# Smaller per-pass expert capacity in the MoE routing, with the slot-index constant row adjusted to match

A Trainium2 kernel in raw Bass, reviewed for correctness before it was run.

## The reference

~~~python
import jax, jax.numpy as jnp
from jax import lax
import numpy as np
D_MODEL = 1024
BATCH = 1
SEQ = 256
DEPTH = 2
DEC_BATCH = 8
DEC_SEQ = 8
PAST_LEN = 1024
PAGE_SIZE = 128
N_A_LAYERS = DEPTH // 2
N_B_LAYERS = DEPTH - N_A_LAYERS
N_DENSE = (DEPTH + 1) // 2
N_MOE = DEPTH // 2
CHUNK = 128
N_GROUPS = 8
D_GATE = 2 * D_MODEL
N_HEADS = 8
Q_RANK = 3 * D_MODEL // 8
KV_RANK = D_MODEL // 4
D_NOPE = 128
D_ROPE = 64
D_V = 128
QBLOCK = 128
ROPE_THETA = 10000.0
D_FF = 2816
N_EXPERTS = 8
TOP_K = 2
EPS = 1e-6
ATTN_SCALE = (D_NOPE + D_ROPE) ** -0.5
kernel_name = 'yoco_chunk_gmlp_mla_moe_step'
def rmsnorm(x, g):
    xf = x.astype(jnp.float32)
    y = xf * lax.rsqrt(jnp.mean(xf * xf, axis=-1, keepdims=True) + EPS)
    return (y * g.astype(jnp.float32)).astype(x.dtype)
def rope(x, pos):
    half = D_ROPE // 2
    inv = ROPE_THETA ** (-jnp.arange(half, dtype=jnp.float32) / half)
    ang = pos.astype(jnp.float32)[:, None] * inv[None, :]
    shape = (ang.shape[0],) + (1,) * (x.ndim - 3) + (half,)
    cos = jnp.cos(ang).reshape(shape)
    sin = jnp.sin(ang).reshape(shape)
    xf = x.astype(jnp.float32)
    x1, x2 = xf[..., :half], xf[..., half:]
    return jnp.concatenate([x1 * cos - x2 * sin, x1 * sin + x2 * cos], axis=-1).astype(x.dtype)
def chunk_gmlp(x, norm_g, w_in, b_in, sgu_g, w_s, b_s, w_out, b_out):
    bsz, s, _ = x.shape
    L = min(s, CHUNK)
    h = rmsnorm(x, norm_g)
    z = jax.nn.gelu(h @ w_in + b_in)
    u, v = z[..., :D_GATE], z[..., D_GATE:]
    v = rmsnorm(v, sgu_g)
    vg = v.reshape(bsz, s // L, L, N_GROUPS, D_GATE // N_GROUPS)
    w = w_s[:, :L, :L] * jnp.tril(jnp.ones((L, L), w_s.dtype))
    mix = jnp.einsum('gij,bnjgc->bnigc', w, vg) + b_s[:, :L].T[None, None, :, :, None]
    out = (u * mix.reshape(bsz, s, D_GATE)) @ w_out + b_out
    return out, v
def dense_swiglu(h, wg, wu, wd):
    return (jax.nn.silu(h @ wg) * (h @ wu)) @ wd
def moe_swiglu(h, w_router, wg, wu, wd):
    shp = h.shape
    t = h.reshape(-1, D_MODEL)
    probs = jax.nn.softmax((t @ w_router).astype(jnp.float32), axis=-1)
    top_p, top_i = lax.top_k(probs, TOP_K)
    top_p = top_p / jnp.sum(top_p, axis=-1, keepdims=True)
    gates = jnp.sum(jax.nn.one_hot(top_i, N_EXPERTS, dtype=jnp.float32) * top_p[..., None], axis=-2)
    gates = gates.astype(h.dtype)
    def expert(acc, xs):
        wg_e, wu_e, wd_e, g_e = xs
        y = (jax.nn.silu(t @ wg_e) * (t @ wu_e)) @ wd_e
        return acc + g_e[:, None] * y, None
    out, _ = lax.scan(expert, jnp.zeros_like(t), (wg, wu, wd, gates.T))
    return out.reshape(shp)
def channel_mixer(x, layer, p):
    h = rmsnorm(x, p['f_norm_g'][layer])
    i = layer // 2
    if layer % 2 == 0:
        return dense_swiglu(h, p['d_w_gate'][i], p['d_w_up'][i], p['d_w_down'][i])
    return moe_swiglu(h, p['m_w_router'][i], p['m_w_gate'][i], p['m_w_up'][i], p['m_w_down'][i])
def shared_key_side(x, pos, kv_norm_g, w_dkv, kv_lat_g, w_kr, kr_g):
    h = rmsnorm(x, kv_norm_g)
    c = rmsnorm(h @ w_dkv, kv_lat_g)
    kr = rope(rmsnorm(h @ w_kr, kr_g), pos)
    return c, kr
def key_rms_scale(c, w_uk):
    k = jnp.einsum('tr,rhd->thd', c, w_uk).astype(jnp.float32)
    return lax.rsqrt(jnp.mean(k * k, axis=-1) + EPS)
def mla_attend_block(q_abs, q_rope, qpos, c, kr, r, kpos):
    s = (jnp.einsum('bqhr,bkr->bhqk', q_abs, c).astype(jnp.float32) * jnp.swapaxes(r, 1, 2)[:, :, None, :]
         + jnp.einsum('bqhd,bkd->bhqk', q_rope, kr).astype(jnp.float32))
    s = jnp.where(kpos[None, :] <= qpos[:, None], s * ATTN_SCALE, -jnp.inf)
    prob = jax.nn.softmax(s, axis=-1).astype(c.dtype)
    return jnp.einsum('bhqk,bkr->bqhr', prob, c)
def mla_attend(q_abs, q_rope, qpos, c, kr, r, kpos):
    bsz, q_len = q_abs.shape[:2]
    L = min(q_len, QBLOCK)
    nb = q_len // L
    def split(a):
        return jnp.swapaxes(a.reshape((bsz, nb, L) + a.shape[2:]), 0, 1)
    o = lax.map(lambda blk: mla_attend_block(blk[0], blk[1], blk[2], c, kr, r, kpos),
                (split(q_abs), split(q_rope), qpos.reshape(nb, L)))
    return jnp.swapaxes(o, 0, 1).reshape(bsz, q_len, N_HEADS, KV_RANK)
def mla_mixer(x, pos, c, kr, r, kpos, norm_g, w_dq, q_lat_g, w_uq, qn_g, qr_g, w_o, kn_g, w_uk, w_uv):
    bsz, s, _ = x.shape
    h = rmsnorm(x, norm_g)
    cq = rmsnorm(h @ w_dq, q_lat_g)
    q = jnp.einsum('bsr,rhd->bshd', cq, w_uq)
    qn = rmsnorm(q[..., :D_NOPE], qn_g)
    qr = rope(rmsnorm(q[..., D_NOPE:], qr_g), pos)
    q_abs = jnp.einsum('bshd,rhd->bshr', qn * kn_g, w_uk)
    o_lat = mla_attend(q_abs, qr, pos, c, kr, r, kpos)
    o = jnp.einsum('bshr,rhd->bshd', o_lat, w_uv)
    return o.reshape(bsz, s, N_HEADS * D_V) @ w_o
def trunk(x, pos, past_c, past_kr, p):
    v_rows = []
    c_new = kr_new = c_all = kr_all = r_all = kpos = None
    for layer in range(DEPTH):
        if layer < N_A_LAYERS:
            a = layer
            out, v = chunk_gmlp(x, p['a_norm_g'][a], p['a_w_in'][a], p['a_b_in'][a], p['a_sgu_g'][a],
                                p['a_w_s'][a], p['a_b_s'][a], p['a_w_out'][a], p['a_b_out'][a])
            x = x + out
            v_rows.append(v)
        else:
            if layer == N_A_LAYERS:
                c_new, kr_new = shared_key_side(x, pos, p['kv_norm_g'], p['w_dkv'], p['kv_lat_g'],
                                                p['w_kr'], p['kr_g'])
                if past_c is None:
                    c_all, kr_all, kpos = c_new, kr_new, pos
                else:
                    c_all = jnp.concatenate([past_c, c_new], axis=1)
                    kr_all = jnp.concatenate([past_kr, kr_new], axis=1)
                    kpos = jnp.arange(c_all.shape[1], dtype=jnp.int32)
                w_uk = p['w_uk']
                r_all = lax.map(lambda cb: key_rms_scale(cb, w_uk), c_all)
            b = layer - N_A_LAYERS
            x = x + mla_mixer(x, pos, c_all, kr_all, r_all, kpos, p['b_norm_g'][b], p['b_w_dq'][b],
                              p['b_q_lat_g'][b], p['b_w_uq'][b], p['b_qn_g'][b], p['b_qr_g'][b],
                              p['b_w_o'][b], p['kn_g'], p['w_uk'], p['w_uv'])
        x = x + channel_mixer(x, layer, p)
    return x, c_new, kr_new, jnp.stack(v_rows)
def setup_inputs(seed: int = 0) -> dict:
    key = jax.random.key(seed)
    ks = jax.random.split(key, 40)
    f32 = jnp.float32
    def nrm(k, shape, scale):
        return scale * jax.random.normal(k, shape, f32)
    def gain(k, shape):
        return 1.0 + 0.05 * jax.random.normal(k, shape, f32)
    n_pages = PAST_LEN // PAGE_SIZE
    n_pool = (5 * DEC_BATCH * n_pages) // 4
    perm = jax.random.permutation(ks[4], n_pool)[: DEC_BATCH * n_pages]
    page_table = perm.reshape(DEC_BATCH, n_pages).astype(jnp.int32)
    na, nb = N_A_LAYERS, N_B_LAYERS
    return {
        'x_prompt': nrm(ks[0], (BATCH, SEQ, D_MODEL), 1.0),
        'x_sample': nrm(ks[1], (DEC_BATCH, DEC_SEQ, D_MODEL), 1.0),
        'cache_latent': nrm(ks[2], (n_pool, PAGE_SIZE, KV_RANK), 1.0),
        'cache_krope': nrm(ks[3], (n_pool, PAGE_SIZE, D_ROPE), 1.0),
        'page_table': page_table,
        'a_norm_g': gain(ks[5], (na, D_MODEL)),
        'a_w_in': nrm(ks[6], (na, D_MODEL, 2 * D_GATE), D_MODEL ** -0.5),
        'a_b_in': nrm(ks[7], (na, 2 * D_GATE), 0.02),
        'a_sgu_g': gain(ks[8], (na, D_GATE)),
        'a_w_s': nrm(ks[9], (na, N_GROUPS, CHUNK, CHUNK), CHUNK ** -0.5),
        'a_b_s': 1.0 + nrm(ks[10], (na, N_GROUPS, CHUNK), 0.02),
        'a_w_out': nrm(ks[11], (na, D_GATE, D_MODEL), D_GATE ** -0.5),
        'a_b_out': nrm(ks[12], (na, D_MODEL), 0.02),
        'kv_norm_g': gain(ks[13], (D_MODEL,)),
        'w_dkv': nrm(ks[14], (D_MODEL, KV_RANK), D_MODEL ** -0.5),
        'kv_lat_g': gain(ks[15], (KV_RANK,)),
        'w_kr': nrm(ks[16], (D_MODEL, D_ROPE), D_MODEL ** -0.5),
        'kr_g': gain(ks[17], (D_ROPE,)),
        'kn_g': gain(ks[18], (D_NOPE,)),
        'w_uk': nrm(ks[19], (KV_RANK, N_HEADS, D_NOPE), KV_RANK ** -0.5),
        'w_uv': nrm(ks[20], (KV_RANK, N_HEADS, D_V), KV_RANK ** -0.5),
        'b_norm_g': gain(ks[21], (nb, D_MODEL)),
        'b_w_dq': nrm(ks[22], (nb, D_MODEL, Q_RANK), D_MODEL ** -0.5),
        'b_q_lat_g': gain(ks[23], (nb, Q_RANK)),
        'b_w_uq': nrm(ks[24], (nb, Q_RANK, N_HEADS, D_NOPE + D_ROPE), Q_RANK ** -0.5),
        'b_qn_g': gain(ks[25], (nb, D_NOPE)),
        'b_qr_g': gain(ks[26], (nb, D_ROPE)),
        'b_w_o': nrm(ks[27], (nb, N_HEADS * D_V, D_MODEL), (N_HEADS * D_V) ** -0.5),
        'f_norm_g': gain(ks[28], (DEPTH, D_MODEL)),
        'd_w_gate': nrm(ks[29], (N_DENSE, D_MODEL, D_FF), D_MODEL ** -0.5),
        'd_w_up': nrm(ks[30], (N_DENSE, D_MODEL, D_FF), D_MODEL ** -0.5),
        'd_w_down': nrm(ks[31], (N_DENSE, D_FF, D_MODEL), D_FF ** -0.5),
        'm_w_router': nrm(ks[32], (N_MOE, D_MODEL, N_EXPERTS), D_MODEL ** -0.5),
        'm_w_gate': nrm(ks[33], (N_MOE, N_EXPERTS, D_MODEL, D_FF), D_MODEL ** -0.5),
        'm_w_up': nrm(ks[34], (N_MOE, N_EXPERTS, D_MODEL, D_FF), D_MODEL ** -0.5),
        'm_w_down': nrm(ks[35], (N_MOE, N_EXPERTS, D_FF, D_MODEL), D_FF ** -0.5),
    }
def reference(x_prompt, x_sample, cache_latent, cache_krope, page_table,
              a_norm_g, a_w_in, a_b_in, a_sgu_g, a_w_s, a_b_s, a_w_out, a_b_out,
              kv_norm_g, w_dkv, kv_lat_g, w_kr, kr_g, kn_g, w_uk, w_uv,
              b_norm_g, b_w_dq, b_q_lat_g, b_w_uq, b_qn_g, b_qr_g, b_w_o,
              f_norm_g, d_w_gate, d_w_up, d_w_down, m_w_router, m_w_gate, m_w_up, m_w_down):
    p = {
        'a_norm_g': a_norm_g, 'a_w_in': a_w_in, 'a_b_in': a_b_in, 'a_sgu_g': a_sgu_g,
        'a_w_s': a_w_s, 'a_b_s': a_b_s, 'a_w_out': a_w_out, 'a_b_out': a_b_out,
        'kv_norm_g': kv_norm_g, 'w_dkv': w_dkv, 'kv_lat_g': kv_lat_g, 'w_kr': w_kr, 'kr_g': kr_g,
        'kn_g': kn_g, 'w_uk': w_uk, 'w_uv': w_uv,
        'b_norm_g': b_norm_g, 'b_w_dq': b_w_dq, 'b_q_lat_g': b_q_lat_g, 'b_w_uq': b_w_uq,
        'b_qn_g': b_qn_g, 'b_qr_g': b_qr_g, 'b_w_o': b_w_o,
        'f_norm_g': f_norm_g, 'd_w_gate': d_w_gate, 'd_w_up': d_w_up, 'd_w_down': d_w_down,
        'm_w_router': m_w_router, 'm_w_gate': m_w_gate, 'm_w_up': m_w_up, 'm_w_down': m_w_down,
    }
    pos_p = jnp.arange(x_prompt.shape[1], dtype=jnp.int32)
    y_p, lat_p, kr_p, _ = trunk(x_prompt, pos_p, None, None, p)
    n_seq, n_pages = page_table.shape
    past_len = n_pages * cache_latent.shape[1]
    past_c = cache_latent[page_table].reshape(n_seq, past_len, KV_RANK)
    past_kr = cache_krope[page_table].reshape(n_seq, past_len, D_ROPE)
    pos_s = past_len + jnp.arange(x_sample.shape[1], dtype=jnp.int32)
    y_s, lat_s, kr_s, v_s = trunk(x_sample, pos_s, past_c, past_kr, p)
    return (y_p, y_s, lat_p, kr_p, lat_s, kr_s, v_s)
_drawn_inputs = setup_inputs
def setup_inputs(seed=0):
    import zlib
    import numpy as np
    out = dict(_drawn_inputs(seed))
    spreads = {}
    factors = {'kn_g': 6.11, 'b_qn_g': 6.305, 'b_qr_g': 6.229}
    for name, (base, spread) in spreads.items():
        noise = np.random.default_rng([zlib.crc32(name.encode()), seed]).standard_normal(out[name].shape)
        drawn = base * np.exp(spread * noise) if base else spread * noise
        out[name] = __import__('jax').numpy.asarray(drawn.astype(out[name].dtype))
    for name, factor in factors.items():
        out[name] = (out[name] * factor).astype(out[name].dtype)
    return out
~~~

## The kernel before

This version passed the check below.

Parts that the change does not touch are left out, as marked.

~~~python
import concourse.bass as bass
from concourse import mybir
from contextlib import ExitStack
P = 128
D_MODEL, SEQ, DEC_BATCH, DEC_SEQ = 1024, 256, 8, 8
PAST_LEN, PAGE = 1024, 128
D_GATE, N_GROUPS, N_HEADS = 2048, 8, 8
Q_RANK, KV_RANK, D_NOPE, D_ROPE = 384, 256, 128, 64
D_FF, N_EXPERTS = 2816, 8
EPS = 1e-6
ATTN_SCALE = (D_NOPE + D_ROPE) ** -0.5
MASKED = -1e30
NT = 3
ROWS = [128, 128, DEC_BATCH * DEC_SEQ]
NTOK = sum(ROWS)
NSMP = ROWS[2]
KC = D_MODEL // P
N_PAGES = PAST_LEN // PAGE
FF_CH = D_FF // P
FF_BL = FF_CH // 2
NKEYS = PAST_LEN + NSMP
CAP = 128
MAX_EXTRA = 4
NITEM = N_EXPERTS + MAX_EXTRA
C_ID, C_TRIU, C_CAUS, C_BLK, C_REP, C_NEWM, C_IOTA = 0, 128, 256, 384, 448, 512, 1024
C_VALID, C_PRI, C_EIDX, C_COS, C_SIN = 1152, 1155, 1163, 1179, 1275
C_END = 1371
G_A, G_BU, G_F0, G_KV, G_B, G_QL, G_QN, G_KN, G_F1 = 0, 8, 24, 32, 40, 48, 51, 52, 53
G_END = 61
def tok(t):
    return slice(t * P, t * P + ROWS[t])
def yoco_step(nc, xp, xs_in, c_lat, c_kr, ptab, consts, cols, b_v, sgu_g, w_in, wsT, b_s, w_out, b_out,
              kv_lat_g, kr_g, qr_g, w_ckr, w_uk, w_ukT, w_uv, w_dq, w_uq, w_o, w_router,
              d_gu, d_down, m_gu, m_down, y_p, y_s, lat_p, kr_p, lat_s, kr_s, v_s):
    f32, i32 = mybir.dt.float32, mybir.dt.int32
    ALU, ACT, AX = mybir.AluOpType, mybir.ActivationFunctionType, mybir.AxisListType.X
    MUL, ADD, SUB = ALU.mult, ALU.add, ALU.subtract
    ctx = ExitStack()
    with ctx:
        def sb(name, shape, dt=f32):
            return ctx.enter_context(nc.sbuf_tensor(name, shape, dt))
        def sem(name):
            return ctx.enter_context(nc.semaphore(name))
        X = sb("X", [P, NT, D_MODEL])
        WSLOT, NW = 4096, 5
        W = sb("W", [P, NW * WSLOT])
        K = sb("K", [P, C_END])
        G = sb("G", [P, G_END])
        brow = sb("brow", [P, KV_RANK + 2 * D_ROPE])
        pages_i = sb("pages_i", [1, DEC_BATCH * N_PAGES], i32)
        st = sb("st", [P, 128])
        rs_m, rs_t = sb("rs_m", [P, 64]), sb("rs_t", [P, 64])
        ARENA = 107 * 256
        arena = sb("arena", [P, ARENA])
        def area(kb, *shape):
            at, n = int(kb * 256), 1
            for s in shape:
                n *= s
            assert at + n <= ARENA
            v = arena[:, at:at + n]
            if len(shape) == 2:
                return v.rearrange("p (a b) -> p a b", a=shape[0])
            if len(shape) == 3:
                return v.rearrange("p (a b c) -> p a b c", a=shape[0], b=shape[1])
            if len(shape) == 4:
                return v.rearrange("p (a b c d) -> p a b c d", a=shape[0], b=shape[1], c=shape[2])
            return v
        ident, triu, causal = K[:, C_ID:C_ID + P], K[:, C_TRIU:C_TRIU + P], K[:, C_CAUS:C_CAUS + P]
        iota = K[:, C_IOTA:C_IOTA + P]
        XS = area(60.5, NT, D_MODEL)
        hT = area(72.5, KC, NTOK)
        hbT = area(82.5, KC, NTOK)
        V = area(0, NT, D_GATE)
        uT = area(24, 16, NTOK)
        bv_bc = area(44, D_GATE)
        sgu_bc = area(52, D_GATE)
        vjunk = area(60.5, D_GATE)
        bs_raw = area(102.5, N_GROUPS, P)
        bs_bc = area(82.5, N_GROUPS, NTOK)
        ws = area(92.5, N_GROUPS, P)
        bout_bc = area(96.5, D_MODEL)
        ws_new = area(100.5, N_GROUPS, DEC_BATCH, DEC_SEQ)
        gtmp = area(102.5, 2, NTOK)
        wrep = area(105, N_GROUPS, DEC_SEQ)
        ffT = area(0, FF_CH, NTOK)
        sg = area(28, 2, NTOK)
        wuk = area(0, 2, N_HEADS * D_NOPE)
        wuv = area(8, 2, N_HEADS * P)
        Cn = area(16, NT, KV_RANK)
        KRn = area(19, NT, D_ROPE)
        cTn = area(20, 2, NTOK)
        krTn = area(22.5, NTOK)
        qrP = area(24, N_HEADS, SEQ)
        qrS = area(32, DEC_BATCH, N_HEADS, DEC_SEQ)
        qnT = area(34, N_HEADS, NTOK)
        wukT = area(44, N_HEADS, KV_RANK)
        cqs = area(52, NT, Q_RANK)
        cqT = area(56.5, 3, NTOK)
        Q = area(60.5, NT, N_HEADS, D_NOPE + D_ROPE)
        QR = area(78.5, NT, N_HEADS, D_ROPE)
        qjunk = area(84.5, N_HEADS, D_NOPE + D_ROPE)
        kjunk = area(102.5, N_HEADS, D_NOPE)
        krtmp = area(92.5, NT, D_ROPE)
        rope1, rope2 = area(94.5, N_HEADS, 32), area(95.5, N_HEADS, 32)
        krope1, krope2 = area(93.5, NT, 32), area(94, NT, 32)
        qaP = area(60.5, 2, N_HEADS, SEQ)
        Rb = area(76.5, N_HEADS, SEQ)
        qaS = area(88.5, DEC_BATCH, 2, N_HEADS * DEC_SEQ)
        OLTp = area(34, 2, N_HEADS, SEQ)
        sP = area(52, 2, SEQ)
        PTp = area(54, 2, 2, P)
        cT = area(34, 2, PAST_LEN)
        krT = area(42.25, PAST_LEN)
        S = area(46.35, NKEYS)
        stmp = area(52, NKEYS)
        Rs = area(56.25, NKEYS)
        RsN = area(23.75, NSMP)
        qab = area(25, 2, N_HEADS * DEC_SEQ)
        qrb = area(26, N_HEADS * DEC_SEQ)
        oT = area(60.5, N_HEADS, NTOK)
        sksb = area(74.5, N_PAGES, N_HEADS * DEC_SEQ)
        rnb = area(58, N_HEADS * DEC_SEQ)
        OLTs = area(70.5, DEC_BATCH, 2, N_HEADS, DEC_SEQ)
        Cpg = [area(92.5, N_PAGES, KV_RANK), area(76.5, N_PAGES, KV_RANK)]
        KRpg = [area(100.5, N_PAGES, D_ROPE), area(102.5, N_PAGES, D_ROPE)]
        PT = area(104.5, 9, N_HEADS * DEC_SEQ)
        sjunk = area(84.5, N_HEADS, D_NOPE)
        Sel = area(24, NT, P)
        SelT = area(26, NTOK)
        xgT = area(28, KC, P)
        gsil = area(32, 2, 256)
        hmul = area(34, 2, 256)
        hmT = area(36, 2, 2, P)
        yg = area(38, D_MODEL)
        gt = area(42, 24, 24)
        item_pos = area(45, NITEM, NT)
        item_gate = area(45.5, NITEM, NT)
        posc = area(46, NT)
        gatec = area(46.1, NT)
        gslot = area(46.2, 1)
        ones = area(50, P)
        wr = area(47, KC, N_EXPERTS)
        xtab = area(48, 8, 48)
        cnt_i = sb("cnt_i", [1, 1 + MAX_EXTRA], i32)
        SS, RSTD, SSV, RSV = 0, 4, 8, 12
        SCK, RCK = 16, 24
        SQL, RQL = 32, 36
        SKN = 40
        SQN, SQR = 64, 88
        PMX, PNM, PSUM_, PRC = 112, 114, 116, 118
        SMX, SNM, SSUM, SRC = 120, 121, 122, 123
        sks = sb("sks", [P, N_PAGES, N_HEADS])
        bank = [ctx.enter_context(nc.psum_tensor(f"bank{i}", [P, 512], f32)) for i in range(8)]
        s_const, s_x, s_rows, s_gm, s_mla, s_wr, s_pt = (sem(n) for n in (
            "const_loaded", "x_loaded", "rows_loaded", "gmlp_rows_loaded", "mla_weights_loaded",
            "router_loaded", "page_table_loaded"))
        w_ready = [sem(f"w_ready{i}") for i in range(NW)]
        w_used = sem("w_used")
        s_out, y_out = sem("keys_written"), sem("y_written")
        rnb_done = sem("new_key_rstd")
        s_zero = sem("zeroed")
        v_out = sem("v_rows_written")
        chain = sem("vector_chain")
        achain = sem("scalar_chain")
        x_ready = [sem(f"x_ready{i}") for i in range(5)]
        nsq = [sem(f"norm_squares{i}") for i in range(4)]
        nxs = [sem(f"norm_scaled{i}") for i in range(4)]
        ntr = [sem(f"norm_transposed{i}") for i in range(4)]
        nht = [sem(f"norm_evacuated{i}") for i in range(4)]
        (v_mm, v_biased, v_gelu, v_sq, v_norm, u_mm, u_done, rep_mm, ws_done, mix_mm, gu_done, gout_mm,
         g_mm, silu_done, up_mm, ff_done, dout_mm) = (sem(n) for n in (
             "v_mm", "v_biased", "v_gelu", "v_squares", "v_normed", "u_mm", "u_gelu", "ws_replicated",
             "ws_ready", "mix_mm", "gated", "gmlp_out_mm", "gate_mm", "silu_done", "up_mm", "ff_done",
             "dense_out_mm"))
        (ckr_mm, ckr_sq, c_new, kr_new, dq_mm, dq_sq, cq_scaled, cq_tr, cqT_done, ck_tr, ckT_done, kn_mm,
         kn_sq, kn_red, q_mm, q_copied, q_sq, q_scaled, qn_tr, qr_tr, qnT_done, qrT_done, qa_mm, qa_act, qa_dve,
         rb_mm, rb_done) = (sem(n) for n in (
             "ckr_mm", "ckr_squares", "c_new", "kr_new", "dq_mm", "dq_squares", "cq_scaled",
             "cq_transposed", "cqT_done", "ck_transposed", "ckT_done", "new_key_mm", "new_key_squares",
             "new_key_reduced", "q_mm", "q_copied", "q_squares", "q_scaled", "qn_transposed", "qr_transposed",
             "qnT_done", "qrT_done", "qabs_mm", "qabs_act", "qabs_dve", "r_spread", "r_copied"))
        (ps_mm, ps_max, ps_exp, ps_prob, pp_tr, pp_done, po_mm, po_done, oTp_mm, oTp_done, oTs_mm, oTs_done,
         wo_mm) = (sem(n) for n in (
             "p_scores_mm", "p_max", "p_exp", "p_prob", "p_prob_tr", "p_probT", "p_out_mm", "p_out",
             "oT_prompt_mm", "oT_prompt", "oT_sample_mm", "oT_sample", "wo_mm"))
        pg_ready = [sem("pages_ready0"), sem("pages_ready1")]
        (q_picked, pg_tr, pg_ev, kk_mm, kk_sq, kk_red, kk_rstd, sa_mm, sb_mm, sb_ev, rr_tr, rr_ev, ss_a, ss_done,
         se_exp, se_prob, st_tr, st_done, so_mm, so_done) = (sem(n) for n in (
             "query_picked", "page_transposed", "page_evacuated", "key_mm", "key_squares", "key_reduced",
             "key_rstd", "score_c_mm", "score_r_mm", "score_r_copied", "r_transposed", "r_evacuated",
             "score_c_read", "scores_max", "s_exp", "s_prob", "s_prob_tr", "s_probT", "s_out_mm", "s_out"))
        (lg_mm, lg_max, lg_exp, mask_done, cum_mm, table_done) = (sem(n) for n in (
            "logits_mm", "logits_max", "logits_exp", "routed", "ranks_mm", "tables_done"))
        gu_ready = [sem(f"expert_gu_ready{i}") for i in range(4)]
        dn_ready = [sem(f"expert_down_ready{i}") for i in range(2)]
        (gu_used, dn_used, e_silu, e_h, e_tr, e_trd, sel_done, ga_mm, ga_done, selT_mm, selT_done, y_mm, y_done,
         sc_mm, sc_done) = (sem(n) for n in (
             "expert_gu_mm", "expert_down_used", "expert_silu", "expert_h", "expert_h_tr", "expert_hT",
             "selection_done", "gather_mm", "gathered", "selT_mm", "selT_done", "expert_y_mm",
             "expert_y_gated", "scatter_mm", "scattered"))
        def rows_of(w, a, b):
            return w[a * P:b * P, :].rearrange("(k p) n -> p k n", p=P)
        items = []
        for n in list(range(4, 8)) + list(range(4)):
            items.append((rows_of(w_in, 0, KC)[:, :, n * 512:(n + 1) * 512], KC, 512))
        IT_OUT = len(items)
        items += [(rows_of(w_out, 4 * n, 4 * n + 4), 4, D_MODEL) for n in range(4)]
        IT_GU = len(items)
        items += [(d_gu[n], KC, 512) for n in range(FF_BL)]
        IT_DN = len(items)
        items += [(rows_of(d_down, 4 * n, min(4 * n + 4, FF_CH)), min(4, FF_CH - 4 * n), D_MODEL) for n in range(6)]
        IT_CK = len(items)
        items.append((rows_of(w_ckr, 0, KC), KC, KV_RANK + D_ROPE))
        IT_DQ = len(items)
        items.append((rows_of(w_dq, 0, KC), KC, Q_RANK))
        IT_UQ = len(items)
        items += [(rows_of(w_uq, 0, 3)[:, :, n * 768:(n + 1) * 768], 3, 768) for n in range(2)]
        IT_WO = len(items)
        items += [(rows_of(w_o, 4 * n, 4 * n + 4), 4, D_MODEL) for n in range(2)]
        def weights(n):
            _, k, c = items[n]
            return W[:, n % NW * WSLOT:n % NW * WSLOT + k * c].rearrange("p (k c) -> p k c", k=k)
# ... lines 223 to 226 left out
        GU_USES, DN_USES = [3, 3, 3, 2], [6, 5]
# ... lines 228 to 231 left out
        MG = {}
# ... lines 233 to 244 left out
        MGL = list(MG.values())
# ... lines 246 to 364 left out
        def _(act):
            A = nc.scalar.activation
# ... lines 367 to 409 left out
            for t in range(NT):
                R = slice(0, ROWS[t])
# ... lines 412 to 419 left out
            for t in range(NT):
                R = slice(0, ROWS[t])
# ... lines 422 to 434 left out
            for o in range(6):
                t, hf = o // 2, o % 2
                R = slice(0, ROWS[t])
# ... lines 438 to 442 left out
            for o in range(12):
                t, n = o // 4, o % 4
                R = slice(0, ROWS[t])
# ... lines 446 to 568 left out
        def _(dve):
            V_ = nc.vector
            TT, TS, STT, RED, CP = V_.tensor_tensor, V_.tensor_scalar, V_.scalar_tensor_tensor, V_.tensor_reduce, V_.tensor_copy
# ... lines 572 to 576 left out
            def rstd(out, mean, scale=1.0):
                n = out.shape[-1]
                R = slice(0, out.shape[0])
# ... lines 580 to 588 left out
            def norm(s, outs):
                for t in range(NT):
                    R = slice(0, ROWS[t])
# ... lines 592 to 620 left out
            for t in range(NT):
                R = slice(0, ROWS[t])
# ... lines 623 to 635 left out
            for t in range(NT):
                R = slice(0, ROWS[t])
# ... lines 638 to 656 left out
            for t in range(NT):
                R = slice(0, ROWS[t])
# ... lines 659 to 676 left out
            for t in range(NT):
                R = slice(0, ROWS[t])
# ... lines 679 to 687 left out
            for t in range(NT):
                R = slice(0, ROWS[t])
# ... lines 690 to 750 left out
            SEQ_LINKS = 15
# ... lines 752 to 797 left out
            NE, F, FA, FB = 14, 15, 16, 17
# ... lines 799 to 842 left out
            for k in range(2):
                i = TS(gt[:, F, 8 * k:8 * k + 8], g(NE, 8), float(CAP * (k + 1)), None, ALU.is_gt)
            link(i)
            link(CP(g(FA, 16), g(F, 16)))
# ... lines 847 to 853 left out
            for k in range(2):
                xp3 = xtab[:, 0, :].rearrange("p (t k e) -> p t k e", t=3, k=2)
                xg3 = xtab[:, 1, :].rearrange("p (t k e) -> p t k e", t=3, k=2)
                TS(xp3[:, :, k, :], g3(PO), -float(CAP * (k + 1)), None, ADD)
                i = CP(xg3[:, :, k, :], g3(GA))
            link(i)
# ... lines 860 to 870 left out
            def select(e, first=False):
# ... lines 872 to 875 left out
                for t in range(NT):
                    R = slice(0, ROWS[t])
# ... lines 878 to 928 left out
        def _(pe):
            T = nc.tensor.transpose
# ... lines 931 to 1104 left out
                    n, nkt = it - 1, (it - 1) % 2 + 1
                    pe.wait_ge(ps_prob, n + 1)
                    if n >= 2:
                        pe.wait_ge(pp_done, n - 1)
                    for k in range(nkt):
                        i = T(bank[2 + n % 2][:, k * P:(k + 1) * P], sP[:, n % 2, k * P:(k + 1) * P], ident)
                    i.then_inc(pp_tr, 1)
                if it >= 2:
                    n, nkt = it - 2, it % 2 + 1
                    pe.wait_ge(pp_done, n + 1)
                    if n >= 2:
                        pe.wait_ge(po_done, n - 1)
                    for r in range(2):
                        for k in range(nkt):
                            i = mm(bank[4 + n % 2][:, r * P:(r + 1) * P], Cn[:, k, r * P:(r + 1) * P], PTp[:, n % 2, k, :],
                                   start=(k == 0), stop=(k == nkt - 1))
                    i.then_inc(po_mm, 1)
            pe.wait_ge(po_done, 16)
            for h in range(N_HEADS):
                for r in range(2):
                    i = mm(bank[h][:, 0:SEQ], wuv[:, r, h * P:(h + 1) * P], OLTp[:, r, h, :], start=(r == 0), stop=(r == 1))
                i.then_inc(oTp_mm, 1)
            pe.wait_ge(oTp_done, 8)
            def page_tr(b, par, p):
                if p < 2:
                    pe.wait_ge(rr_ev, 2 * b) if not isinstance(b, int) or b else None
                if not (isinstance(b, int) and b == 0 and p < 2):
                    pe.wait_ge(pg_ev, 8 * b + p - 1)
                k = bank[4 + p % 2]
                for r in range(2):
                    T(k[:, r * P:(r + 1) * P], Cpg[par][:, p, r * P:(r + 1) * P], ident)
                T(k[0:64, 2 * P:3 * P], KRpg[par][:, p, :], ident).then_inc(pg_tr, 1)
            def outputs_mm(b, par):
                pe.wait_ge(s_const, 32)
                pe.wait_ge(se_prob, b + 1)
                for p in range(N_PAGES):
                    T(bank[6][:, p * 64:(p + 1) * 64], S[0:64, p * P:(p + 1) * P], ident[0:64, 0:64])
                T(bank[7][0:64, 0:64], S[0:64, PAST_LEN:NKEYS], ident[0:64, 0:64]).then_inc(st_tr, 1)
                pe.wait_ge(st_done, b + 1)
                for r in range(2):
                    o = bank[7][:, 128 + r * 64:192 + r * 64]
                    for p in range(N_PAGES):
                        mm(o, Cpg[par][:, p, r * P:(r + 1) * P], PT[:, p, :], start=(p == 0), stop=False)
                    i = mm(o, Cn[0:64, 2, r * P:(r + 1) * P], PT[0:64, 8, :], start=False, stop=True)
                i.then_inc(so_mm, 1)
            def seq_pe(b, par, kth, first):
                pe.wait_ge(pg_ready[par], 256 * kth + 256)
                page_tr(b, par, 0)
                for p in range(N_PAGES):
                    if p < N_PAGES - 1:
                        page_tr(b, par, p + 1)
                    pe.wait_ge(pg_ev, 8 * b + p + 1)
                    if not (first and p < 2):
                        pe.wait_ge(kk_sq, 8 * b + p - 1)
                    if not first and p < 2:
                        pe.wait_ge(sb_ev, 3 * b)
                        pe.wait_ge(ss_a, 3 * b)
                    for hf in range(2):
                        for r in range(2):
                            i = mm(bank[2 * (p % 2) + hf][:, :], cT[:, r, p * P:(p + 1) * P], wuk[:, r, hf * 512:(hf + 1) * 512],
                                   start=(r == 0), stop=(r == 1))
                    i.then_inc(kk_mm, 1)
                    if p == 3 and not first:
                        outputs_mm(b - 1, 1 - par)
                pe.wait_ge(q_picked, b + 1)
                if not first:
                    pe.wait_ge(so_done, b)
                for n in range(2):
                    for r in range(2):
                        i = mm(bank[6 + n][0:64, :], qab[:, r, :], cT[:, r, n * 512:(n + 1) * 512], start=(r == 0), stop=(r == 1))
                    i.then_inc(sa_mm, 1)
                pe.wait_ge(kk_sq, 8 * b + 8)
                for r in range(2):
                    mm(bank[2][0:64, 0:64], qab[:, r, :], cTn[:, r, SEQ:NTOK], start=(r == 0), stop=(r == 1))
                for n in range(2):
                    mm(bank[n][0:64, :], qrb[0:64, :], krT[0:64, n * 512:(n + 1) * 512], start=True, stop=True).then_inc(sb_mm, 1)
                mm(bank[2][0:64, 64:128], qrb[0:64, :], krTn[0:64, SEQ:NTOK], start=True, stop=True).then_inc(sb_mm, 1)
                pe.wait_ge(s_const, 32)
                pe.wait_ge(kk_rstd, b + 1)
                for n in range(2):
                    for p in range(4):
                        i = T(bank[4 + n][0:64, p * P:(p + 1) * P],
                              sksb[:, 4 * n + p, :], ident)
                    i.then_inc(rr_tr, 1)
            over_sequences(pe, seq_pe)
            outputs_mm(DEC_BATCH - 1, 1)
            pe.wait_ge(so_done, 8)
            for h in range(N_HEADS):
                if h >= 4:
                    pe.wait_ge(oTs_done, h - 3)
                for r in range(2):
                    i = mm(bank[h % 4][:, 0:NSMP], wuv[:, r, h * P:(h + 1) * P], OLTs[:, :, r, h, :], start=(r == 0), stop=(r == 1))
                i.then_inc(oTs_mm, 1)
            pe.wait_ge(oTs_done, 8)
            residual_mm(IT_WO, N_HEADS, lambda c, t: oT[:, c, tok(t)], None, wo_mm)
            norm(3)
            pe.wait_ge(s_wr, 16)
            for t in range(NT):
                for k in range(KC):
                    i = mm(bank[0][0:ROWS[t], 8 * t:8 * t + 8], hT[:, k, tok(t)], wr[:, k, :], start=(k == 0), stop=(k == KC - 1))
            i.then_inc(lg_mm, 1)
            pe.wait_ge(mask_done, 1)
            for t in range(NT):
                for u in range(t + 1):
                    mm(bank[1][:, 8 * t:8 * t + 8], triu if u == t else ones, gt[:, 8, 8 * u:8 * u + 8],
                       start=(u == 0), stop=(u == t))
            for u in range(NT):
                i = mm(bank[1][:, 24:32], ones, gt[:, 8, 8 * u:8 * u + 8], start=(u == 0), stop=(u == 2))
            i.then_inc(cum_mm, 1)
            def gather_mm(e, halves=(0, 1)):
                if 0 in halves:
                    pe.wait_ge(sel_done, e + 1)
                for hf in halves:
                    for k in range(4):
                        for t in range(NT):
                            R = slice(0, ROWS[t])
                            i = mm(bank[6 + hf][:, k * P:(k + 1) * P], XS[R, t, (4 * hf + k) * P:(4 * hf + k + 1) * P],
                                   Sel[R, t, :], start=(t == 0), stop=(t == 2))
                    i.then_inc(ga_mm, 1)
            def scatter_mm(e):
                pe.wait_ge(y_done, 2 * e + 2)
                for n in range(6):
                    t, hf = n // 2, n % 2
                    if n >= 2:
                        pe.wait_ge(sc_done, 6 * e + n - 1)
                    mm(bank[6 + hf][0:ROWS[t], :], SelT[:, tok(t)], yg[:, hf * 512:(hf + 1) * 512], start=True, stop=True)\
                        .then_inc(sc_mm, 1)
            def h_tr(e, j):
                pe.wait_ge(e_h, 11 * e + j + 1)
                wait_pair(pe, e_trd, e, j)
                for q in range(2):
                    i = T(bank[4 + j % 2][:, q * P:(q + 1) * P], hmul[:, j % 2, q * P:(q + 1) * P], ident)
                i.then_inc(e_tr, 1)
            def down_mm(e, j):
                pe.wait_ge(e_trd, 11 * e + j + 1)
                pe.wait_ge(dn_ready[j % 2], dn_count(e, j))
                if j == 0 and not (isinstance(e, int) and e == 0):
                    pe.wait_ge(y_done, 2 * e)
                for q in range(2):
                    for hf in range(2):
                        i = mm(bank[hf][:, :], hmT[:, j % 2, q, :], Wdn[j % 2][:, q, hf * 512:(hf + 1) * 512],
                               start=(j == 0 and q == 0), stop=(j == FF_BL - 1 and q == 1))
                i.then_inc(dn_used, 1)
            def pass_pe(e, prev, nxt):
                for j in range(FF_BL):
                    if j == 0:
                        pe.wait_ge(ga_done, 2 * e + 2)
                    pe.wait_ge(gu_ready[j % 4], gu_count(e, j))
                    wait_pair(pe, e_h, e, j)
                    for k in range(KC):
                        if k == 4 and j:
                            h_tr(e, j - 1)
                        i = mm(bank[2 + j % 2][:, :], xgT[:, k, :], Wgu[j % 4][:, k, :], start=(k == 0), stop=(k == KC - 1))
                    i.then_inc(gu_used, 1)
                    if j:
                        down_mm(e, j - 1)
                    if j == 1:
                        if prev:
                            scatter_mm(e - 1)
                            pe.wait_ge(sc_done, 6 * e)
                        for t in range(NT):
                            R = slice(0, ROWS[t])
                            T(bank[6][:, tok(t)], Sel[R, t, :], ident[R, R])
                        for t in range(NT):
                            R = slice(0, ROWS[t])
                            i = mm(bank[7][:, 0:1], Sel[R, t, :], gatec[R, t:t + 1], start=(t == 0), stop=(t == 2))
                        i.then_inc(selT_mm, 1)
                if nxt:
                    pe.wait_ge(selT_done, e + 1)
                    gather_mm(e + 1, (0,))
                h_tr(e, FF_BL - 1)
                if nxt:
                    gather_mm(e + 1, (1,))
                down_mm(e, FF_BL - 1)
                pe.wait_ge(dn_used, 11 * e + 11)
                pe.sem_inc(y_mm, 1)
            gather_mm(0)
            over_passes(pe, pass_pe)
            scatter_mm(N_EXPERTS - 1)
            def pe_further(i):
                e = i + N_EXPERTS
                pe.wait_ge(sc_done, 6 * e)
                gather_mm(e)
                pass_pe(e, False, False)
                scatter_mm(e)
            further(pe, pe_further)
_OUTS = [("y_p", (SEQ, D_MODEL)), ("y_s", (64, D_MODEL)), ("lat_p", (SEQ, KV_RANK)), ("kr_p", (SEQ, D_ROPE)),
         ("lat_s", (64, KV_RANK)), ("kr_s", (64, D_ROPE)), ("v_s", (64, D_GATE))]
def _constants():
    import numpy as np
    K = np.zeros((P, C_END), np.float32)
    r = np.arange(P)
    K[:, C_ID:C_ID + P] = np.eye(P)
    K[:, C_TRIU:C_TRIU + P] = r[:, None] <= r[None, :]
    K[:, C_CAUS:C_CAUS + P] = np.where(r[None, :] <= r[:, None], 0, MASKED)
    K[0:64, C_BLK:C_BLK + 64] = np.kron(np.eye(8), np.ones((8, 8)))
    K[0:8, C_REP:C_REP + 64] = np.tile(np.eye(8), (1, 8))
    h, q, b, b2, s = np.ix_(*[np.arange(8)] * 5)
    new = np.where((b == b2) & (s <= q) & (h >= 0), 0, MASKED)
    K[0:64, C_NEWM:C_NEWM + 512] = new.reshape(64, 512)
    K[:, C_IOTA:C_IOTA + P] = r[None, :]
    K[:, C_VALID:C_VALID + 3] = r[:, None] < np.array(ROWS)[None, :]
    K[:, C_PRI:C_PRI + 8] = np.arange(8, 0, -1)[None, :]
    K[:, C_EIDX:C_EIDX + 16] = np.tile(np.arange(8), 2)[None, :]
    pos = np.stack([r, r + P, PAST_LEN + r % DEC_SEQ], 1).astype(np.float32)
    half = D_ROPE // 2
    inv = np.float32(10000.0) ** (-np.arange(half, dtype=np.float32) / np.float32(half))
    ang = pos[:, :, None] * inv[None, None, :]
    K[:, C_COS:C_COS + 96] = np.cos(ang).reshape(P, 96)
    K[:, C_SIN:C_SIN + 96] = np.sin(ang).reshape(P, 96)
    return K
def kernel(**x):
    import numpy as np
    import concourse.bacc as bacc
    from concourse.bass_utils import run_bass_kernel_spmd
    x = {k: np.asarray(v) for k, v in x.items()}
    def columns(v):
        return v.reshape(-1, P).T
    def gate_up(g, u):
        n = g.shape[0]
        w = np.stack([a.reshape(n, KC, P, FF_BL, 256) for a in (g, u)], 4)
        return np.ascontiguousarray(w.transpose(0, 3, 2, 1, 4, 5)).reshape(n, FF_BL, P, KC * 512)
    G = np.concatenate([columns(x[k].reshape(-1)) if isinstance(k, str) else columns(k) for k in (
        "a_norm_g", x["a_b_in"][0, :D_GATE], x["f_norm_g"][0], "kv_norm_g", "b_norm_g", "b_q_lat_g", "b_qn_g",
        "kn_g", x["f_norm_g"][1])], 1)
    md = x["m_w_down"][0].reshape(N_EXPERTS, FF_BL, 2, P, D_MODEL).transpose(0, 1, 3, 2, 4)
    data = {
        "xp": x["x_prompt"][0], "xs_in": x["x_sample"].reshape(64, D_MODEL), "c_lat": x["cache_latent"],
        "c_kr": x["cache_krope"], "ptab": x["page_table"].reshape(1, -1), "consts": _constants(), "cols": G,
        "b_v": x["a_b_in"][:, D_GATE:], "sgu_g": x["a_sgu_g"], "w_in": x["a_w_in"][0],
        "wsT": x["a_w_s"][0].transpose(2, 0, 1), "b_s": x["a_b_s"].reshape(1, -1), "w_out": x["a_w_out"][0],
        "b_out": x["a_b_out"], "kv_lat_g": x["kv_lat_g"][None], "kr_g": x["kr_g"][None], "qr_g": x["b_qr_g"],
        "w_ckr": np.concatenate([x["w_dkv"], x["w_kr"]], 1), "w_uk": x["w_uk"].reshape(KV_RANK, -1),
        "w_ukT": x["w_uk"].transpose(2, 1, 0), "w_uv": x["w_uv"].reshape(KV_RANK, -1), "w_dq": x["b_w_dq"][0],
        "w_uq": x["b_w_uq"][0].reshape(Q_RANK, -1), "w_o": x["b_w_o"][0],
        "w_router": x["m_w_router"][0].reshape(KC, P, N_EXPERTS).transpose(1, 0, 2),
        "d_gu": gate_up(x["d_w_gate"], x["d_w_up"])[0].reshape(FF_BL, P, KC, 512), "d_down": x["d_w_down"][0],
        "m_gu": gate_up(x["m_w_gate"][0], x["m_w_up"][0]), "m_down": np.ascontiguousarray(md).reshape(N_EXPERTS, FF_BL, P, 2048),
    }
    nc = bacc.Bacc("TRN2", target_bir_lowering=False, num_devices=1)
    arrays, args = {}, {}
    for name, a in data.items():
        a = np.ascontiguousarray(a)
        arrays["in_" + name] = a
        args[name] = nc.dram_tensor("in_" + name, a.shape, mybir.dt.from_np(a.dtype), kind="ExternalInput").ap()
    for name, shape in _OUTS:
        args[name] = nc.dram_tensor("out_" + name, shape, mybir.dt.float32, kind="ExternalOutput").ap()
    yoco_step(nc, **args)
    r = run_bass_kernel_spmd(nc, [arrays], core_ids=[0]).results[0]
    y_p, y_s, lat_p, kr_p, lat_s, kr_s, v_s = (r["out_" + n] for n, _ in _OUTS)
    return (y_p[None], y_s.reshape(8, 8, -1), lat_p[None], kr_p[None], lat_s.reshape(8, 8, -1),
            kr_s.reshape(8, 8, -1), v_s.reshape(1, 8, 8, -1))
~~~

## The change

Each expert pass now takes at most 110 tokens instead of 128, so an expert with a heavier load sends its remaining tokens to the additional passes that run after the eight regular ones. The thresholds and rank offsets of those passes follow `CAP`. The slot-index row in the constants keeps 0 to 109 and holds a negative marker in the last 18 slots, so that those slots select no token while the tiles stay 128 wide.

~~~diff
--- before.py
+++ after.py
@@ -18,9 +18,9 @@
 N_PAGES = PAST_LEN // PAGE
 FF_CH = D_FF // P
 FF_BL = FF_CH // 2
 NKEYS = PAST_LEN + NSMP
-CAP = 128
+CAP = 110
 MAX_EXTRA = 4
 NITEM = N_EXPERTS + MAX_EXTRA
 C_ID, C_TRIU, C_CAUS, C_BLK, C_REP, C_NEWM, C_IOTA = 0, 128, 256, 384, 448, 512, 1024
 C_VALID, C_PRI, C_EIDX, C_COS, C_SIN = 1152, 1155, 1163, 1179, 1275
@@ -1301,9 +1301,9 @@
     K[0:8, C_REP:C_REP + 64] = np.tile(np.eye(8), (1, 8))
     h, q, b, b2, s = np.ix_(*[np.arange(8)] * 5)
     new = np.where((b == b2) & (s <= q) & (h >= 0), 0, MASKED)
     K[0:64, C_NEWM:C_NEWM + 512] = new.reshape(64, 512)
-    K[:, C_IOTA:C_IOTA + P] = r[None, :]
+    K[:, C_IOTA:C_IOTA + P] = np.where(r < 110, r, -5)[None, :]
     K[:, C_VALID:C_VALID + 3] = r[:, None] < np.array(ROWS)[None, :]
     K[:, C_PRI:C_PRI + 8] = np.arange(8, 0, -1)[None, :]
     K[:, C_EIDX:C_EIDX + 16] = np.tile(np.arange(8), 2)[None, :]
     pos = np.stack([r, r + P, PAST_LEN + r % DEC_SEQ], 1).astype(np.float32)
~~~

## The check

The check is the build for the chip, then a run in the instruction-level simulator with its race detector on. The run must end, and the outputs must be finite and agree with the reference within bounds. The ways it can end:

A. it passes
B. a data race: two accesses to the same memory (SBUF, PSUM or DRAM) that nothing orders, a PSUM bank conflict among them
C. a semaphore race: a wait that different increments can meet, or an increment or clear that is not ordered with a wait and can change what the wait sees
D. deadlock or hang: instructions wait on each other for ever, whether the build finds the cycle, the simulator stops, or the run times out
E. NaN or inf turns up in an output or on the way
F. wrong values: finite, but they differ from the reference by more than the check allows
G. a read of memory that was never written or still holds another tile's data, or an access out of bounds
H. the build refuses the kernel: no space, an operand or instruction that the hardware rules do not allow, or a check of the builder such as low-precision accumulation
I. the chip stops the program with an error

## The review, before the run

**What changes on the machine.** Only immediates and constant data change. `CAP` feeds `float(CAP * (k + 1))` in the `is_gt` test and `-float(CAP * (k + 1))` in the rank shift. `iota` is the row that `select` should compare with `posc` to build `Sel`; the body of `select` is not shown. No instruction, address, tile, bank or semaphore changes in the visible code.

**Checked and found safe**
- Shapes: `Sel`, `xgT`, `hmT` and `yg` stay 128 slots wide, and all 128 columns are still written. An empty slot gives zero columns, as an underfilled expert did before.
- Passes per expert: one base plus two further passes cover 330 ranks, and there are 320 tokens, so `range(2)` is enough.
- Total further passes: there are 640 assignments. At 128 at most four were possible. At 110, five experts with 111 tokens need five (555 ≤ 640), which exceeds `MAX_EXTRA = 4`. The bound is no longer proven, but five such experts against a mean load of 80 is unlikely.
- PE order in a further pass: `pe.wait_ge(sc_done, 6 * e)` drains the previous scatter before `gather_mm(e)` reuses banks 6 and 7. `sel_done` at e+1, `ga_done` at 2e+2 and `y_done` at 2e+2 continue the regular counts. `scatter_mm(e)` increments `sc_mm` six times, matching the 6e arithmetic.
- Base pass: routed ranks run from 0. Ranks of 110 and above match nothing in the new row. An unrouted token presumably holds -1 or something far away, so -5 does not catch it.

**The doubtful place: the marker -5 in a further pass.** The table for further passes is filled by `TS(xp3[:, :, k, :], g3(PO), -float(CAP * (k + 1)), None, ADD)`. This shifts every token of the expert, including those already served. With k = 0, ranks 0..109 become -110..-1.

Under the old row, 0..127, every negative value was harmless. Now the token of rank 105 becomes 105 − 110 = −5, and slots 110..127 all hold −5. An equality compare sets 18 ones in that token's row of `Sel`.

Nothing visible later cancels this:
- `gather_mm` copies the token's activations into 18 slots of `xgT`.
- The gates are not masked by pass: `CP(xg3[:, :, k, :], g3(GA))` copies the full gate. The matmul `mm(bank[7][:, 0:1], Sel[R, t, :], gatec[R, t:t + 1], ...)` therefore gives each of the 18 slots the real gate.
- `scatter_mm` contracts over slots with `SelT`, so 18 gated copies are added to that token's row. The base pass has already added the correct one.

Rank 105 always exists when the count exceeds 110, so every overflowing expert spoils one row of `y_p` or `y_s`. With a gate near 0.5 and expert output of a few tenths, the error is several units against outputs of order one or two. It is finite, and far above rounding.

**Does an expert overflow?** The mean is 640/8 = 80, and independent routing gives a deviation near 8. Tokens share a component, though: GELU has a positive mean that passes through `w_out` and the attention values. A common shift of about 0.2 in logits moves a load by nearly 20 tokens. The largest of eight loads then lies near 110, so overflow is about even on the data alone. A capacity of 110 saves no compute because the tiles stay 128 wide. Its evident use is to exercise the further passes, which makes an overflow more likely. If none occurs, the result is identical to before.

A smaller risk is that the further-pass code runs for the first time and shows an ordering fault. The visible PE part gives no sign of one.

**Least trust:** `np.where(r < 110, r, -5)` against the shifted ranks. A marker below every reachable value, such as -1000, would be safe.

A 0.27, B 0.02, C 0.02, D 0.03, E 0.01, F 0.62, G 0.01, H 0.01, I 0.01

Forecast: F

## The result

The version gave wrong values.

~~~text
output 0 (1, 256, 1024): relative error 3.939e-06 (under 2e-2 is asked for); farthest at (0, 171, 383): 1.893707275390625 for 1.8937886953353882
output 1 (8, 8, 1024): relative error 4.402e-01 (under 2e-2 is asked for); farthest at (2, 5, 110): -22.576555252075195 for -2.8542044162750244
output 2 (1, 256, 256): relative error 8.120e-07 (under 2e-2 is asked for); farthest at (0, 215, 170): -2.622220754623413 for -2.622224807739258
output 3 (1, 256, 64): relative error 1.908e-06 (under 2e-2 is asked for); farthest at (0, 139, 1): 0.7738969922065735 for 0.7738592028617859
output 4 (8, 8, 256): relative error 7.754e-07 (under 2e-2 is asked for); farthest at (4, 1, 127): -1.333978533744812 for -1.333975076675415
output 5 (8, 8, 64): relative error 1.115e-05 (under 2e-2 is asked for); farthest at (2, 3, 1): 1.6607166528701782 for 1.6605432033538818
output 6 (1, 8, 8, 2048): relative error 6.390e-07 (under 2e-2 is asked for); farthest at (0, 5, 6, 1773): 7.186581611633301 for 7.1865644454956055
~~~

## The repair

A later version passed the same check. Against the failing version:

~~~diff
--- before.py
+++ after.py
@@ -1296,19 +1296,19 @@
     r = np.arange(P)
     K[:, C_ID:C_ID + P] = np.eye(P)
     K[:, C_TRIU:C_TRIU + P] = r[:, None] <= r[None, :]
     K[:, C_CAUS:C_CAUS + P] = np.where(r[None, :] <= r[:, None], 0, MASKED)
     K[0:64, C_BLK:C_BLK + 64] = np.kron(np.eye(8), np.ones((8, 8)))
     K[0:8, C_REP:C_REP + 64] = np.tile(np.eye(8), (1, 8))
     h, q, b, b2, s = np.ix_(*[np.arange(8)] * 5)
     new = np.where((b == b2) & (s <= q) & (h >= 0), 0, MASKED)
     K[0:64, C_NEWM:C_NEWM + 512] = new.reshape(64, 512)
-    K[:, C_IOTA:C_IOTA + P] = np.where(r < 110, r, -5)[None, :]
+    K[:, C_IOTA:C_IOTA + P] = np.where(r < 110, r, -5000)[None, :]
     K[:, C_VALID:C_VALID + 3] = r[:, None] < np.array(ROWS)[None, :]
     K[:, C_PRI:C_PRI + 8] = np.arange(8, 0, -1)[None, :]
     K[:, C_EIDX:C_EIDX + 16] = np.tile(np.arange(8), 2)[None, :]
     pos = np.stack([r, r + P, PAST_LEN + r % DEC_SEQ], 1).astype(np.float32)
     half = D_ROPE // 2
     inv = np.float32(10000.0) ** (-np.arange(half, dtype=np.float32) / np.float32(half))
     ang = pos[:, :, None] * inv[None, None, :]
     K[:, C_COS:C_COS + 96] = np.cos(ang).reshape(P, 96)
     K[:, C_SIN:C_SIN + 96] = np.sin(ang).reshape(P, 96)
~~~

## Why

**The fault.** The changed line `K[:, C_IOTA:C_IOTA + P] = np.where(r < 110, r, -5)[None, :]` puts −5 into slots 110 to 127 of the slot-index row, which makes 18 slots. The marker is meant to match no token. It does match one, because the tables of the further passes contain −5.

Those tables are filled by `TS(xp3[:, :, k, :], g3(PO), -float(CAP * (k + 1)), None, ADD)`. The shift is applied to every position, including positions the regular pass has already served. With `CAP = 110` and k = 0, positions 0 to 109 become −110 to −1, and position 105 becomes 105 − 110 = −5.

In the version before, the row held 0 to 127. Every already-served position was negative after the shift and met nothing. That protection depended on the row having no negative entry, and the change removed it.

**From the match to the message.** The body of `select` is left out. The visible uses of `Sel` fit an equality between `iota` and the position column.

1. The regular pass of an overloaded expert handles the token at position 105 once, correctly.
2. In the further pass, its row of `Sel` has 18 ones, in slots 110 to 127.
3. `gather_mm` copies its activations into those 18 slots.
4. The gate is not masked, since `CP(xg3[:, :, k, :], g3(GA))` copies it whole. The matmul with `gatec[R, t:t + 1]` then gives each of the 18 slots the real gate.
5. `scatter_mm` sums over slots with `SelT`, so the token receives 18 extra gated copies.

At (2, 5, 110) the output is −22.5766 against −2.8542, an excess of about −19.72. Divided by 18 this is about −1.10 per copy, a plausible gated expert output. That figure was not measured separately.

The other outputs agree. Output 0 is within 3.939e-06, so no prompt row is visibly spoiled. Outputs 2 to 6, the key and `v` rows, do not go through this MoE and are clean. Element (2, 5) is sample row 21, which is token 277 of 320. That is late enough for a token to hold position 105 in a heavily loaded expert.

**The repair.** It changes only the marker, from −5 to −5000. With k at most 1 the shift is at most 220, so a routed position stays at or above −220 and cannot reach −5000. The empty slots select no routed token again.

This is a cure for the fault: the selection becomes right, and the check is not loosened. The other lines in the repair diff are context. `CAP = 110`, the thresholds, the shift and the unmasked gate copy all stay. The repaired version therefore also shows that the further passes work with this capacity on this data.

**Not settled.** Only the farthest element is printed, so the number of spoiled rows and of overloaded experts is not shown. What position an unrouted token holds is in lines left out. `MAX_EXTRA = 4` is no longer a proven bound: five experts with 111 tokens need 555 of the 640 assignments. That case was not run.

## On a chip

The chip would compute the same wrong rows, since the fault lies in the constant data and in the arithmetic of the selection, not in ordering or in a simulator rule. Nothing would be reported there, and only a comparison with a reference would show it. This rests on the code; no chip run is shown.

## The review in hindsight

The review named the cause and chose the right letter. The deciding step was to run the shift over the tokens already served, not only over the overflow: "the token of rank 105 becomes 105 − 110 = −5, and slots 110..127 all hold −5". It then looked for something that would cancel the match, and closed that hope with the unmasked gate copy and the sum over slots in `scatter_mm`. Its proposed cure, a marker below every reachable value, is what the repair does.

Whether an expert overflows could not be read from the code, and the review said so by giving about even odds. The failing run settles it, because the further pass must have run for the marker to do harm. The size estimate, "several units", was low for the worst element, where the excess is about 19.7. That did not affect the forecast.

## What to carry to other kernels

When a constant row gains a "matches nothing" marker, list every value that is compared with it, in every pass, after every shift. A value outside the valid range in one pass may be an ordinary shifted value in another; choose a marker below the smallest reachable one. Check also whether a second factor, such as a gate, would zero a false match. Here it did not, and 18 slots holding the same marker multiplied the error.
